# A change to a kernel

A Trainium2 kernel in raw Bass. Each change is traced through the code before it is run; then its result is given, and at the end why.

## The inputs

From the reference program:

~~~python
D_MODEL = 1024
BATCH = 1
SEQ = 512
DEPTH = 2
CHUNK = 64
N_MIXERS = 2
HEAD_DIM_GDN = 128
N_HEADS_GDN = D_MODEL // HEAD_DIM_GDN
GDN_DIM = N_HEADS_GDN * HEAD_DIM_GDN
CONV_K = 4
HEAD_DIM_FOX = 64
N_HEADS_FOX = D_MODEL // HEAD_DIM_FOX
FOX_DIM = N_HEADS_FOX * HEAD_DIM_FOX
Q_BLOCK = 128
N_GROUPS = 4
EXPERTS_PER_GROUP = 8
TOP_K = 2
D_EXPERT = D_MODEL // 4
EPS = 1e-6
kernel_name = 'hybrid_gdn_fox_hmoe_adaln'
_drawn_inputs = setup_inputs
def setup_inputs(seed: int = 0) -> dict:
    key = jax.random.key(seed)
    ks = jax.random.split(key, 24)
    nrm = lambda k, shape, s: jax.random.normal(k, shape, jnp.float32) * s
    n_a = (DEPTH + 1) // N_MIXERS
    n_b = DEPTH // N_MIXERS
    gdn_in = 4 * GDN_DIM + 2 * N_HEADS_GDN
    fox_in = 4 * FOX_DIM + N_HEADS_FOX
    dt = jnp.exp(jax.random.uniform(ks[7], (n_a, N_HEADS_GDN), jnp.float32,
                                    minval=math.log(1e-3), maxval=math.log(1e-1)))
    return {
        'x': nrm(ks[0], (BATCH, SEQ, D_MODEL), 1.0),
        'c': nrm(ks[1], (BATCH, D_MODEL), 1.0),
        'ada_w': nrm(ks[2], (DEPTH, D_MODEL, 6 * D_MODEL), 0.5 * D_MODEL ** -0.5),
        'ada_b': nrm(ks[3], (DEPTH, 6 * D_MODEL), 0.02),
        'gdn_w_in': nrm(ks[4], (n_a, D_MODEL, gdn_in), D_MODEL ** -0.5),
        'gdn_conv': nrm(ks[5], (n_a, CONV_K, 3 * GDN_DIM), CONV_K ** -0.5),
        'gdn_a_log': jnp.log(jax.random.uniform(ks[6], (n_a, N_HEADS_GDN), jnp.float32, minval=1.0, maxval=16.0)),
        'gdn_dt_bias': dt + jnp.log(-jnp.expm1(-dt)),
        'gdn_norm': 1.0 + nrm(ks[8], (n_a, HEAD_DIM_GDN), 0.02),
        'gdn_w_out': nrm(ks[9], (n_a, GDN_DIM, D_MODEL), GDN_DIM ** -0.5),
        'fox_w_in': nrm(ks[10], (n_b, D_MODEL, fox_in), D_MODEL ** -0.5),
        'fox_b_f': 3.0 + nrm(ks[11], (n_b, N_HEADS_FOX), 0.5),
        'fox_q_norm': 1.0 + nrm(ks[12], (n_b, HEAD_DIM_FOX), 0.02),
        'fox_k_norm': 1.0 + nrm(ks[13], (n_b, HEAD_DIM_FOX), 0.02),
        'fox_w_out': nrm(ks[14], (n_b, FOX_DIM, D_MODEL), FOX_DIM ** -0.5),
        'moe_w_group': nrm(ks[15], (DEPTH, D_MODEL, N_GROUPS), D_MODEL ** -0.5),
        'moe_b_group': nrm(ks[16], (DEPTH, N_GROUPS), 0.01),
        'moe_w_router': nrm(ks[17], (DEPTH, D_MODEL, N_GROUPS * EXPERTS_PER_GROUP), D_MODEL ** -0.5),
        'moe_b_router': nrm(ks[18], (DEPTH, N_GROUPS * EXPERTS_PER_GROUP), 0.01),
        'moe_w_gate_up': nrm(ks[19], (DEPTH, N_GROUPS, EXPERTS_PER_GROUP, D_MODEL, 2 * D_EXPERT), D_MODEL ** -0.5),
        'moe_w_down': nrm(ks[20], (DEPTH, N_GROUPS, EXPERTS_PER_GROUP, D_EXPERT, D_MODEL), D_EXPERT ** -0.5),
        'final_norm': 1.0 + nrm(ks[21], (D_MODEL,), 0.02),
    }
def setup_inputs(seed=0):
    import zlib
    import numpy as np
    out = dict(_drawn_inputs(seed))
    spreads = {}
    factors = {'gdn_norm': 6.449,
     'fox_b_f': 21.624,
     'fox_q_norm': 33.433,
     'fox_k_norm': 30.823,
     'moe_b_group': 30.096,
     'moe_b_router': 26.563,
     'final_norm': 7.515}
    for name, (base, spread) in spreads.items():
        noise = np.random.default_rng([zlib.crc32(name.encode()), seed]).standard_normal(out[name].shape)
        drawn = base * np.exp(spread * noise) if base else spread * noise
        out[name] = __import__('jax').numpy.asarray(drawn.astype(out[name].dtype))
    for name, factor in factors.items():
        out[name] = (out[name] * factor).astype(out[name].dtype)
    return out
~~~

## The kernel

This version passes the check below. Parts that the changes do not touch are left out, as marked.

~~~python
from contextlib import ExitStack
import numpy as np
import concourse.bass as bass
from concourse import mybir
F32 = mybir.dt.float32
F32R = mybir.dt.float32r
I32 = mybir.dt.int32
ALU = mybir.AluOpType
ACT = mybir.ActivationFunctionType
AX_X = mybir.AxisListType.X
P = 128
T, D = 512, 1024
NT, KD = T // P, D // P
H = 8
# ... lines 15 to 22 left out
ADA_PER_HEAD = 8
ADA_HEADS = 5
PIECES = ((), (0, 1), (2,), (3,), (4, 5), (6,), (7,))
NEG = -1e30
WO = 3 * NT
MIX_W = 16 * H // 2 + 16
C = 64
# ... lines 30 to 32 left out
FIRST = 5
# ... lines 34 to 36 left out
def expert_plan():
# ... lines 38 to 40 left out
    for n, b in enumerate(GROUPS):
        at = FIRST + 4 * n
# ... lines 43 to 61 left out
def ds(i, n):
    return bass.ds(i, n)
# ... lines 64 to 80 left out
def after(eng, sem, n):
    if not isinstance(n, int) or n > 0:
        eng.wait_ge(sem, n)
def build(nc, x, rows, ada_w, ada_b, gdn_w, gdn_ab, gdn_a_log, gdn_dt_bias, gdn_w_out,
          fox_w, fox_f, fox_b_f, fox_w_out, moe_rout_w, moe_rout_b, moe_w_gate_up, moe_w_down, final_norm, out):
    ctx = ExitStack()
    with ctx:
        def sb(name, shape, dt=F32):
            return ctx.enter_context(nc.sbuf_tensor(name, shape, dt))
        def sb_over(tensor_at, name, shape):
            return nc.alloc_sbuf_tensor_at(name, shape, F32R, offset=tensor_at)
        def sb_next():
            return -(-nc.sbuf_base // 32) * 32
# ... lines 94 to 103 left out
        x_at = sb_next()
        X = sb("X", [P, NT, D])
        hT_at = sb_next()
        hT = sb("hT", [P, KD, T])
        wr_at = sb_next()
        Wr = sb("Wr", [P, 4, KD, 512])
        hHi = sb_over(x_at, "hHi", [P, KD, T])
# ... lines 111 to 117 stand in the diff
        ident = sb("ident", [P, P])
        ones = sb("ones", [P, P])
        upto = sb("upto", [P, P])
        before = sb("before", [P, P])
# ... lines 122 to 146 left out
        eps_c = sb("eps_c", [P, 4])
        plan = sb("plan", [P, 3, NE])
# ... lines 149 to 155 stand in the diff
            def __call__(self, *shape, dt=None):
                n = int(np.prod(shape))
                v = arena[:, self.at:self.at + n]
                self.at += n
                assert self.at <= AR, self.at
# ... lines 161 to 168 left out
        OT = cv(KD, T)
        after_ot = cv.at
# ... lines 171 to 174 left out
        def first_item(a):
            rows_of = lambda slot: Wr[:, slot].rearrange("p k n -> p (k n)")
# ... lines 177 to 179 left out
        cv.at += 2
        qkv_at = cv.at
# ... lines 182 to 265 left out
        PS = [ctx.enter_context(nc.psum_tensor(f"PS{i}", [P, 512], F32)) for i in range(8)]
# ... lines 267 to 277 left out
        ada_part, first_rows_ok = sem("ada_part"), sem("first_rows_ok")
# ... lines 279 to 283 left out
        mix_w = sems("mix_w", 2)
# ... lines 285 to 289 left out
        h_hi, h_lo = sem("h_hi"), sem("h_lo")
        w_hi, w_lo, w_lo_pool = sem("w_hi"), sem("w_lo"), sem("w_lo_pool")
# ... lines 292 to 305 left out
        o_ps, osq_ok, osum_ok, sso_ps, ro_ok, ot_ok = (sem(n) for n in ("o_ps", "osq_ok", "osum_ok", "sso_ps", "ro_ok", "ot_ok"))
# ... lines 307 to 312 left out
        on_ok = sem("on_ok")
# ... lines 314 to 318 left out
        M = {n: sem(f"moe_{n}") for n in ("xt_ps", "xt", "gu_ps", "sg", "ac", "at_ps", "at", "dn_ps", "yo", "cp_g", "cp_s")}
# ... lines 320 to 331 left out
        def _(sp):
# ... lines 333 to 358 left out
            section_loads(gdn_w, 1, 1, mix_w[1])
            def expert_load(i, e, slot):
                load(up_rows[slot], moe_w_gate_up[i, ds(e, 1)].rearrange("a p n -> p (a n)"), moe_w[slot])
            def down_load(i, e, slot):
                load(down_w[slot], moe_w_down[i, ds(e, 1)].rearrange("a p n -> p (a n)"), moe_d[slot])
            def ada_loads(d, parts):
                for r in parts:
                    a = d * ADA_PER_HEAD + r
                    if a < 2:
                        sp.wait_ge(ada_ps, ADA_FIRST)
                    else:
                        sp.wait_ge(ada_part, a - 1)
# ... lines 371 to 378 left out
            def head_load(h, slot):
                sp.wait_ge(proj_ps, (h - 1) * 4)
                section_loads(gdn_w, h, slot, mix_w[slot])
            def out_load(w, nh, slot, s):
                load(Wr[:, slot].rearrange("p k n -> p (k n)"), w[nh], s)
            def after_projection(layer):
                sp.wait_ge((proj_ps, fpj_ps)[layer], 4 * H)
                out_load((gdn_w_out, fox_w_out)[layer], 1, 1, mix_w[1])
                if layer == 0:
                    load(X[:], x.rearrange("a (n p) d -> p (a n) d", p=P), x_in)
# ... lines 389 to 396 stand in the diff
            ada_loads(0, (0, 1))
            for d in range(H - 2):
                head_load(d + 2, d % 2)
                if d < ADA_HEADS:
                    ada_loads(d, range(2, ADA_PER_HEAD))
                if d + 1 < ADA_HEADS:
# ... lines 403 to 405 left out
            def sublayer_rows(layer):
                for s in range(2):
                    if layer == 0:
                        sp.wait_ge(ada_out[s], 16 * ADA_HEADS)
# ... lines 410 to 414 left out
                if layer == 0:
                    sp.wait_ge(ot_ok, H)
# ... lines 417 to 422 left out
                        load(modc[:, j, :], ada_row(6 + j)[0].rearrange("(k p) -> p k", p=P), modc_in, slow=True)
# ... lines 424 to 442 stand in the diff
                sp.wait_ge(r_ps, i + 1)
                down_load(i, 4, 4)
                for e in range(2, 4):
                    down_load(i, e, e)
# ... lines 447 to 449 left out
                for s in range(NI):
                    for p in range(FIRST, NP):
                        if ENDS[p - SLOTS] == s:
                            e = expert_at(p)
                            sp.wait_ge(m["gu_ps"], B + s + 1)
                            expert_load(i, e, p % SLOTS)
                    for p in range(FIRST, NP):
                        if ENDS[p - SLOTS] == s - 1:
                            e = expert_at(p)
                            sp.wait_ge(m["dn_ps"], B + s)
                            down_load(i, e, p % SLOTS)
                if i == 0:
                    for p in range(2):
                        sp.wait_ge(m["gu_ps"], max(ENDS[q] for q in ((28, 29), (30, 31))[p]) + 1)
                        section_loads(fox_w, p, p, mix_w[p])
# ... lines 465 to 467 left out
                def pair_of(j):
                    return [sp.value_load(item_i[0:1, ds(j * 2 + u, 1)], min_val=0, max_val=NE - 1) for u in range(2)]
                def up_more(e, u):
                    load(more_rows[u], moe_w_gate_up[i, ds(e, 1)].rearrange("a p n -> p (a n)"), more_up[u])
# ... lines 472 to 538 left out
        def _(pe):
            pairs = [0, 0]
            mm = nc.tensor.matmul
            tr = nc.tensor.transpose
            def tile(ap, n):
                return ap[:, n * P:n * P + P]
# ... lines 545 to 586 left out
            for i in range(2):
                for kk in range(2):
                    at = (2 * i + kk) * 4
# ... lines 590 to 597 left out
            def mm3(out_ap, a_hi, a_lo, b_hi, b_lo, k):
                mm(out_ap, a_hi, b_hi, start=(k == 0), stop=False)
                mm(out_ap, a_hi, b_lo, start=False, stop=False)
                return mm(out_ap, a_lo, b_hi, start=False, stop=(k == KD - 1))
            def project(s, slot, a, b):
                for f in range(a, b):
                    m, k = f // KD, f % KD
                    if m == 0:
                        if isinstance(s, int) and s < 2:
                            pe.wait_ge(w_lo_pool, KD * s + k + 1)
                        else:
                            pe.wait_ge(w_lo, (s - 2) * KD + (k + 1))
                    if m == 0 and isinstance(s, int) and s == 0:
                        pe.wait_ge(h_lo, k + 1)
# ... lines 612 to 621 left out
            mm(PS[5][:, 32:64], ones[:], la, start=True, stop=True).then_inc(decay_ps, 1)
            def ada_parts(d, parts):
                for r in parts:
                    slot = r % 2
                    if r == 4:
                        after(pe, ot_ok, d)
                    pe.wait_ge(ada_in[slot], (d * 6 + (2, 3, 5, 6)[r // 2]) * 16 if slot == 0 else (d * 4 + (r // 2 + 1)) * 16)
                    quarters((PS[2], PS[7])[r // 4], Dr[:, slot, :], r % 4).then_inc(ada_part, 1)
# ... lines 630 to 648 left out
            def delta(d, fill, par, more=True):
# ... lines 650 to 690 left out
                for n in range(NT):
                    last = mm(tile(PS[4], n), tile(kwn, n), tile(XiT, n), start=True, stop=True)
                last.then_inc(wt_ps, 1)
                for n in range(NT):
                    if n == 0:
                        pe.wait_ge(vb_ok, d + 1)
                    last = mm(PS[5][:, 0:P], tile(XiT, n), tile(vb, n), start=True, stop=(n == 0))
                    if n > 0:
# ... lines 699 to 701 left out
                        last = mm(PS[5][:, 0:P], tile(nWT, n), S, start=False, stop=True)
                    last.then_inc(vn_ps, 1)
                    fill(24 + 2 * n, 25 + 2 * n)
                    if n == 0:
                        after(pe, ot_ok, d)
                        pe.wait_ge(qg_ok, d + 1)
                    else:
                        mm(tile(PS[7], n), S, tile(qg, n), start=True, stop=False)
                    pe.wait_ge(vn_ok, d * 4 + (n + 1))
                    last = mm(tile(PS[7], n), vnew[:, n % 2, :], tile(qkT, n), start=(n == 0), stop=True)
                    if n < NT - 1:
                        last = mm(PS[6][:, 0:P], tile(kdec_k, n), vnew[:, n % 2, :], start=True, stop=True)
# ... lines 714 to 716 left out
                    fill(25 + 2 * n, 26 + 2 * n)
                if more:
# ... lines 719 to 737 stand in the diff
            project(0, 0, KD, 4 * KD)
            front(0)
            def step(s, slot):
                delta(s - 1, lambda a, b: project(s, slot, a, b), 1 - slot)
            step(1, 1)
            with pe.Fori(0, 2) as j:
                step(j * 2 + 2, 0)
# ... lines 745 to 767 stand in the diff
                        if u == NT + 2:
                            narrow(2 * layer + 1, [0], routW[:, layer], NG + NE)
                narrow(2 * layer + 1, [1], routW[:, layer], NG + NE)
                rows_turned(layer, NT - 1)
                narrow(2 * layer + 1, [2, 3], routW[:, layer], NG + NE).then_inc(r_ps, 1)
# ... lines 773 to 780 left out
            def experts(i):
# ... lines 782 to 784 left out
                mm(PS[5][:, 0:(NT + 1) * NE], before[:], both, start=True, stop=False)
                for a in range(NT):
                    last = mm(PS[5][:, (a + 1) * NE:(NT + 1) * NE], ones[:],
                              both[:, a * NE:(a + 1) * NE].unsqueeze(1).to_broadcast([P, NT - a, NE]), start=False, stop=(a == NT - 1))
                last.then_inc(r_rank, 1)
                def slot_products(part, c0, c1, cols_of):
                    pe.wait_ge(r_pos, 4 * i + 1 + part)
                    for u in range(2 * NT):
                        last = mm(PS[5][:, 256 + c0:256 + c1], place[:, u, :], cols_of[:, u, 0:c1 - c0], start=(u == 0), stop=(u == 2 * NT - 1))
# ... lines 794 to 799 left out
                def gate_up_parts(out_bank, rows_t, w):
                    for k in range(KD):
                        at = rows_t[:, k % 4, C * (k // 4):C * (k // 4) + C]
# ... lines 803 to 811 left out
                def gate_up_two(out_bank, rows_t, ws):
                    for k in range(KD):
                        for g in range(2):
                            for b in range(2):
                                at = C * (k // 4) + 32 * b
# ... lines 817 to 819 left out
                def down_two(out_bank, act_t, ws):
                    for k in range(2):
                        for g in range(2):
                            for b in range(2):
                                at = C * k + 32 * b
# ... lines 825 to 846 left out
                def down(e):
                    u = e % 2
                    pe.wait_ge(m["at"], B + e + 1)
# ... lines 850 to 879 left out
                with pe.If(n_p > 0):
                    with pe.Fori(0, n_p) as j:
# ... lines 882 to 894 left out
                            down_parts(PS[6 + u], acT[u], Dr[:, u, :]).then_inc(more_pe, 1)
# ... lines 896 to 902 stand in the diff
            for n in range(NT):
# ... lines 904 to 907 left out
            def gate_sums():
                pe.wait_ge(decay_dve, 6)
                w16 = 2 * H
                for n in range(NT):
                    for a in range(n + 1):
                        last = mm(tile(PS[5], n)[0:w16, :], lf[:, a * w16:(a + 1) * w16], (upto if a == n else ones)[:],
                                  start=(a == 0), stop=(a == n))
                last.then_inc(decay_ps, 1)
            def project_pair(p, slot, a, b):
                for f in range(a, b):
                    m, k = f // KD, f % KD
# ... lines 919 to 925 stand in the diff
                               hHi[:, k, :], hLo[:, k, :], k)
                    if k == KD - 1:
                        last.then_inc(fpj_ps, 1)
            def attend(p, fill):
                pe.wait_ge(fev, p * 4 + 2)
                mm(PS[7][:], halves[:], sqr[0], start=True, stop=True).then_inc(fs_ps, 1)
                mm(PS[5][:], halves[:], sqr[1], start=True, stop=True).then_inc(fs_ps, 1)
# ... lines 933 to 938 left out
                def scores(qt):
                    w = (qt + 1) * P
                    if qt == 0:
                        pe.wait_ge(qkh_ok, p * 2 + 2)
                    else:
                        pe.wait_ge(sc_ok, p * 8 + 2 * qt)
                    for a in range(2):
                        mm(PS[2 + a][:, 0:w], tile(qh, qt)[64 * a:64 * a + 64, :], kh[64 * a:64 * a + 64, 0:w],
                           start=True, stop=True).then_inc(sc_ps, 1)
                scores(0)
                for qt in range(NT):
                    fill(*((7, 10), (12, 16), (18, 21), (24, 28))[qt])
                    for a in range(2):
                        u = 2 * qt + a
# ... lines 953 to 957 left out
                        if qt > 0:
                            pe.wait_ge(pt_ok, p * 8 + (u - 1))
                        for n in range(qt + 1):
                            last = tr(tile(PS[4 + a], n), tile(pS[a], n), ident[:])
                        last.then_inc(pt_ps, 1)
                    if qt < NT - 1:
                        scores(qt + 1)
                    fill(*((10, 12), (16, 18), (21, 24), (28, 32))[qt])
                    if qt == 0:
                        after(pe, on_ok, p)
                    pe.wait_ge(pt_ok, p * 8 + (2 * qt + 2))
                    for n in range(qt + 1):
                        for a in range(2):
                            last = mm(tile(PS[6], qt)[64 * a:64 * a + 64, :], vS[:, n, 64 * a:64 * a + 64], tile(pT[a], n),
                                      start=(n == 0), stop=(n == qt))
                    last.then_inc(pv_ps, 1)
            hT_ready(2, NT - 1)
            for k in range(KD + 2):
                if k < KD:
                    mm(PS[6][:, (NT - 1) * 2 * H:NT * 2 * H], tile(hT[:, k, :], NT - 1), fW[:, k, :],
# ... lines 978 to 984 left out
            def pair_step(s, slot):
                attend(s - 1, lambda a, b: project_pair(s, slot, a, b))
            pair_step(1, 1)
# ... lines 988 to 995 stand in the diff
            pairs = [0, 0]
# ... lines 997 to 999 left out
            def cp(dst, src):
                return nc.scalar.copy(dst, src)
# ... lines 1002 to 1007 left out
            def weights_hi(slot, pieces):
                for k in pieces:
                    cp(Whi[:, slot * KD + k, :], Wr[:, slot, k, :]).then_inc(w_hi, 1)
            def h_parts(phase):
# ... lines 1012 to 1016 left out
                for k in range(KD):
                    cp(hHi[:, k, :], hT[:, k, :]).then_inc(h_hi, 1)
# ... lines 1019 to 1034 left out
            def take_tile(phase, n):
# ... lines 1036 to 1042 left out
                cp(hT[:, 0:4, n * P:n * P + P], PS[2 + 2 * (n % 2)][:].rearrange("p (k j) -> p k j", k=4)).then_inc(n_ta, 1)
# ... lines 1044 to 1055 left out
            act.wait_ge(mix_w[0], 16)
            weights_hi(0, range(KD))
            act.wait_ge(n_h, NT)
            for k in range(KD):
                act.wait_ge(h_mod, k + 1)
                cp(hHi[:, k, :], hT[:, k, :]).then_inc(h_hi, 1)
# ... lines 1062 to 1072 left out
            def take_product(s, m):
                act.wait_ge(proj_ps, s * 4 + (m + 1))
                if m == 2:
                    act.wait_ge(conv_ok, s * 3 + 1)
# ... lines 1077 to 1083 stand in the diff
                link(ins)
                link(A(lnk, ssk, ACT.Ln, bias=eps_ap))
                A(rk, lnk, ACT.Exp, scale=-0.5)
                A(irk, lnk, ACT.Exp, scale=0.5).then_inc(rk_ok, 1)
                act.wait_ge(diff_ok, d + 1)
                A(dT, dT, ACT.Exp).then_inc(dT_ok, 1)
                A(egB, PS[2][:], ACT.Exp).then_inc(egb_ok, 1)
                if not isinstance(d, int) or d > 0:
                    head_norm(d - 1)
                A(sqq, qkv[0], ACT.Square, scale=0.128)
                take_gate(d, par)
                take(0)
                act.wait_ge(x1_ps, d + 1)
                cp(Xi, PS[6][:]).then_inc(x1_ok, 1)
                for l in range(1, LEVELS):
                    act.wait_ge(p_ps, d * 6 + l)
                    cp(Pp, PS[4][:]).then_inc(p_ok, 1)
                    if l == 4:
                        take(1)
                    if w_n is not None:
# ... lines 1104 to 1109 stand in the diff
                cp(nWT, PS[4][:]).then_inc(wt_ok, 1)
                take(2)
                ada_item(d, 1)
                for n in range(NT):
                    act.wait_ge(vn_ps, d * 4 + (n + 1))
                    nc.scalar.mul(vnew[:, n % 2, :], PS[5][:, 0:P], rb[:, n:n + 1]).then_inc(vn_ok, 1)
                    silus(s, gate_s[par], n)
                act.wait_ge(o_ps, d + 1)
                A(osq, PS[7][:], ACT.Square).then_inc(osq_ok, 1)
                log_exp_tables()
# ... lines 1120 to 1123 left out
            def take_gate(d, par):
                act.wait_ge(proj_ps, d * 4 + 4)
                cp(gate_s[par], PS[1][:]).then_inc(ev_pj, 1)
# ... lines 1127 to 1136 left out
                    A(qkv[2], qkv[2], ACT.Silu).then_inc(sq_ok, 1)
            def ada_item(d, i):
# ... lines 1139 to 1146 stand in the diff
                    act.wait_ge(mix_w[1], 16)
                    weights_hi(1, range(KD))
# ... lines 1149 to 1151 left out
            step(1, 1, 2)
            with act.Fori(0, 2) as j:
                link.enter(j, 6)
# ... lines 1155 to 1164 stand in the diff
                norm(2 * i + 1)
                act.wait_ge(r_both, 2 * i + 2)
                link(A(gidx, gidx, ACT.Exp))
                A(e21, e21, ACT.Exp).then_inc(r_e, 1)
                def silu(e, u):
                    act.wait_ge(m["gu_ps"], e + (B + 1))
                    if not isinstance(e, int) or e >= 2:
                        act.wait_ge(m["ac"], e + (B - 1))
                    A(sg[u], PS[u][:, 0:P], ACT.Silu).then_inc(m["sg"], 1)
                def act_turned(e, u):
                    act.wait_ge(m["at_ps"], e + (B + 1))
                    if not isinstance(e, int) or e >= 2:
                        act.wait_ge(m["dn_ps"], e + (B - 1))
                    cp(acT[u], PS[4][:, 0:P]).then_inc(m["at"], 1)
                def step(e, q):
                    silu(e, q % 2)
                    if not isinstance(e, int) or e >= 1:
                        act_turned(e - 1, (q + 1) % 2)
                for e in range(0, 5):
                    step(e, e % 4)
                with act.Fori(0, 7) as j:
                    for q in range(4):
                        e0 = 5 + q
                        step(j * 4 + e0, e0 % 4)
                for e in range(33, NI):
                    step(e, e % 4)
                act_turned(NI - 1, 1)
                log_exp_tables()
                if i == 0:
                    act.wait_ge(mix_w[0], MIX_W + 16)
# ... lines 1195 to 1200 left out
                with act.If(n_p > 0):
                    with act.Fori(0, n_p) as j:
# ... lines 1203 to 1206 left out
                        for u in range(2):
                            act.wait_ge(more_pe, jj * 8 + (13 + 2 * u))
                            cp(acT[u], PS[4][:, 0:P]).then_inc(more_act, 1)
# ... lines 1210 to 1219 left out
            def take_pair(p, m):
                act.wait_ge(fpj_ps, p * 4 + (m + 1))
                if m < 2:
# ... lines 1223 to 1225 left out
                    ins = cp(qkr[m], PS[m][:])
                elif m == 2:
                    after(act, vt_ps, p)
                    ins = cp(vT, PS[0][:])
# ... lines 1230 to 1233 left out
            def attend(p, take, par, w_n=None):
                act.wait_ge(fs_ps, p * 2 + 1)
                rsqrt(sqr[0], PS[7][:], 1.0 / 64, eps_c[:, 3:4]).then_inc(fr_ok, 1)
                act.wait_ge(fs_ps, p * 2 + 2)
                rsqrt(sqr[1], PS[5][:], 1.0 / 64, 0.0).then_inc(fr_ok, 1)
                act.wait_ge(vt_ps, p + 1)
                after(act, pv_ps, p * 4)
                cp(vS.rearrange("p n c -> p (n c)"), PS[4][:]).then_inc(vs_ok, 1)
                if w_n is not None:
                    act.wait_ge(mix_w[par], MIX_W + w_n * 16)
                for qt in range(NT):
                    w = (qt + 1) * P
                    for a in range(2):
                        u = 2 * qt + a
                        act.wait_ge(sc_ok, p * 8 + (u + 1))
                        after(act, pt_ps, p * 8 + (u - 1))
                        A(pS[a][:, 0:w], sS[a][:, 0:w], ACT.Exp, bias=nmx[:, u:u + 1],
                          accum_out=rsum[:, u:u + 1]).then_inc(pr_ok, 1)
                    if qt == 0:
                        take(0)
                    if w_n is not None:
                        weights_hi(par, (2 * qt,))
                    for a in range(2):
                        u = 2 * qt + a
                        act.wait_ge(pt_ps, p * 8 + (u + 1))
                        if a == 0:
                            after(act, pv_ps, p * 4 + qt)
                        cp(pT[a][:, 0:w], PS[4 + a][:, 0:w]).then_inc(pt_ok, 1)
                    if qt > 0:
# ... lines 1263 to 1268 stand in the diff
                    act.wait_ge(mix_w[1], MIX_W + 16)
                    weights_hi(1, range(KD))
            def pair_step(s, slot, w_n=None):
                attend(s - 1, lambda m: take_pair(s, m), 1 - slot, w_n)
            pair_step(1, 1, 2)
            with act.Fori(0, 2) as j:
                link.enter(j, 4)
                pair_step(j * 2 + 2, 0, j + 2)
# ... lines 1277 to 1284 stand in the diff
        def _(dve):
            pairs = [0, 0]
# ... lines 1287 to 1340 left out
            dve.wait_ge(n_ta, NT)
            for k in range(KD):
# ... lines 1343 to 1349 stand in the diff
            h_parts(0)
            dve.wait_ge(ab_ps, KD)
# ... lines 1352 to 1366 left out
            TT(kdecay, egl, gc, ALU.subtract).then_inc(decay_dve, 1)
# ... lines 1368 to 1370 left out
            def hcol(ap, d):
                return over(ap[:, ds(d * NT, NT)])
# ... lines 1373 to 1386 left out
            def exponents(d):
                dve.wait_ge(gb_ps, d + 1)
                for n in range(NT):
                    cs = slice(n * P, n * P + P)
                    ins = STT(out=dT[:, cs], in0=PS[2][:, cs], scalar=gc[:, ds(d * NT + n, 1)], in1=negtri[:],
                              op0=ALU.subtract, op1=ALU.add)
                ins.then_inc(diff_ok, 1)
            def ada_item(d, i):
                dve.wait_ge(ada_part, d * ADA_PER_HEAD + 4 * (i + 1))
                after(dve, ada_out[i], d * 16)
                TT(ada_acc[:, i, :], (PS[2], PS[7])[i][:, 0:ADA_W], ada_bias[:, i, :], ALU.add).then_inc(ada_rowok, 1)
            def head_out(d, par):
# ... lines 1399 to 1405 stand in the diff
                link(TT(rb, rk, beta[:, ds(d * NT, NT)], ALU.mult))
# ... lines 1407 to 1424 left out
                if not isinstance(d, int) or d > 0:
                    head_out(d - 1, 1 - par)
                for l in range(1, LEVELS):
# ... lines 1428 to 1433 left out
                    if l in (3, 6) and (not isinstance(d, int) or d < ADA_HEADS):
                        ada_item(d, l // 3 - 1)
# ... lines 1436 to 1442 stand in the diff
                           ALU.subtract).then_inc(w_lo, 1)
# ... lines 1444 to 1447 left out
                for n in range(NT - 1):
# ... lines 1449 to 1451 left out
                    else:
                        dve.wait_ge(s_ok, d * 3 + n)
                        STT(out=S, in0=S, scalar=egl[:, ds(d * NT + n, 1)], in1=PS[6][:, 0:P],
# ... lines 1455 to 1464 left out
            delta(0, 1, 0)
            with dve.Fori(0, 2) as j:
                link.enter(j, 2 * (4 + 3 * (CONV - 1)))
# ... lines 1468 to 1477 stand in the diff
                link(TS(modq[:, layer, 1, :], modq[:, layer, 1, :], 1.0, None, ALU.add))
                dve.wait_ge(slots_ps, 4 * layer + 1)
                TT(routB[:, layer, :], routB[:, layer, :], PS[3][:, 0:NG + NE], ALU.add)
                for k in range(KD):
                    ins = TS(routW[:, layer, k, :], routW[:, layer, k, :], modq[:, layer, 1, k:k + 1], None, ALU.mult)
                ins.then_inc(r_pos, 1)
                dve.wait_ge(x_in, 16 * (layer + 2))
                dve.wait_ge(gate_in, 48 * layer + 16)
                for u in range(2 * NT):
                    nh, n = u // NT, u % NT
                    cs = slice(nh * 512, nh * 512 + 512)
                    dve.wait_ge(wo_ps, layer * 2 * NT + u + 1)
                    if u > 0:
                        dve.wait_ge(wo_ok, layer * WO + u)
                    link(TT(ymul, PS[u % 2][:], gateB[:, cs], ALU.mult))
                    TT(X[:, n, cs], X[:, n, cs], ymul, ALU.add).then_inc(wo_ok, 1)
                    if u == NT:
                        scale_one(phase)
                    if u > NT:
                        take_tile(phase, u - NT - 1)
                    if NT < u < 2 * NT - 1:
                        h_tile(phase, u - NT - 1)
                    if u == 2 * NT - 2:
                        h_tile(phase, 2)
                take_tile(phase, NT - 1)
                h_tile(phase, NT - 1)
            def route(i):
# ... lines 1505 to 1531 left out
                TT(e21, m2, m1, ALU.subtract).then_inc(r_both, 1)
# ... lines 1533 to 1649 left out
            def experts(i):
# ... lines 1651 to 1669 left out
                def step(e, q, more=True, y_n=None):
                    product(e, q % 2)
                    if not isinstance(e, int) or e >= 1:
                        if more:
                            rows(e + 1, (q + 1) % 2)
                        result(e - 1, (q + 1) % 2, y_free(e - 1) if isinstance(e, int) else y_n)
# ... lines 1676 to 1758 left out
            STT(out=lf, in0=tf1, scalar=0.0, in1=tf2, op0=ALU.min, op1=ALU.subtract).then_inc(decay_dve, 1)
            dve.wait_ge(decay_ps, 2)
            TS(cumn[0:2 * H, :], PS[5][0:2 * H, :], -1.0, None, ALU.mult).then_inc(decay_dve, 1)
            def attend(p):
                dve.wait_ge(fr_ok, p * 2 + 1)
                STT(out=qh, in0=qkr[0], scalar=cols[:, 105:106], in1=sqr[0], op0=ALU.mult, op1=ALU.mult).then_inc(qkh_ok, 1)
                dve.wait_ge(fr_ok, p * 2 + 2)
                STT(out=kh, in0=qkr[1], scalar=cols[:, 106:107], in1=sqr[1], op0=ALU.mult, op1=ALU.mult).then_inc(qkh_ok, 1)
                for qt in range(NT):
                    w = (qt + 1) * P
                    for a in range(2):
                        u = 2 * qt + a
                        dve.wait_ge(sc_ps, p * 8 + (u + 1))
                        if qt == 0:
                            dve.wait_ge(cbt_ok, p * 2 + (a + 1))
                        after(dve, pr_ok, p * 8 + (u - 1))
                        dve.sem_inc(dve_passed, 1)
                        link(nc.vector.tensor_tensor_reduce(out=sS[a][:, 0:w], in0=PS[2 + a][:, 0:w],
                                                            in1=cbT[a][:, offs[qt]:offs[qt] + w], scale=1.0, scalar=3 * NEG,
                                                            op0=ALU.add, op1=ALU.max, accum_out=mx[:, u:u + 1]))
                        TS(nmx[:, u:u + 1], mx[:, u:u + 1], -1.0, None, ALU.mult).then_inc(sc_ok, 1)
                    for a in range(2):
                        u = 2 * qt + a
# ... lines 1782 to 1787 stand in the diff
                dve.wait_ge(sgt_ok, p + 1)
                dve.wait_ge(pv_ps, p * 4 + 4)
                TT(OT[:, ds(p, 1), :].rearrange("p a t -> p (a t)"), PS[6][:], sgate, ALU.mult).then_inc(on_ok, 1)
            attend(0)
            with dve.Fori(1, H) as p:
# ... lines 1793 to 1798 stand in the diff
            combine(1)
        @block.gpsimd
        def _(pool):
# ... lines 1802 to 1832 left out
            def weights_lo(slot, n, pieces=range(KD)):
                for k in pieces:
                    pool.wait_ge(w_hi, n + (k + 1))
                    at = ds(slot * KD + k, 1)
                    if not isinstance(slot, int):
                        passed()
                    g.tensor_tensor(Wlo[:, at, :], Wr[:, 0:2].rearrange("p s k n -> p (s k) n")[:, at, :], Whi[:, at, :],
                                    ALU.subtract).then_inc(w_lo_pool, 1)
# ... lines 1841 to 1844 left out
            def head_rows(s):
# ... lines 1846 to 1850 left out
                g.tensor_copy(lah, la[:, ds(s * NT, NT)]).then_inc(row_ok, 1)
            def delta(d, s, par):
                if s is not None:
                    head_rows(s)
                pool.wait_ge(at_ok, d + 1)
                passed()
                for l in range(1, LEVELS):
                    g.tensor_tensor(t4(nt[l]), t4(aT), negmask[:, l:l + 1, :].to_broadcast([P, NT, P]), ALU.mult).then_inc(nt_ok, 1)
# ... lines 1859 to 1866 left out
            def experts(i):
# ... lines 1868 to 1885 left out
                def take(e, u):
                    g.tensor_copy(gidx_i[:, u, :], slot_g[:, ds(e, 1)]).then_inc(m["cp_g"], 1)
# ... lines 1888 to 1894 left out
                def put(e, q, y_n):
# ... lines 1896 to 1899 left out
                    g.tensor_copy(sidx[:, u, :], slot_i[:, ds(e, 1)]).then_inc(m["cp_s"], 1)
# ... lines 1901 to 1919 left out
                def gather_more(j, u):
                    g.tensor_copy(gidx_i[:, u, :], slot_g[:, ds(j * 2 + (u + NI), 1)]).then_inc(more_cp[i], 1)
                def scatter_more(j, u):
                    g.tensor_copy(sidx[:, 2 + u, :], slot_i[:, ds(j * 2 + (u + NI), 1)]).then_inc(more_cp[i], 1)
# ... lines 1924 to 1938 left out
                with pool.If(n_p > 0):
                    with pool.Fori(0, n_p) as j:
# ... lines 1941 to 1967 left out
            for r in range(NE):
                g.memset(plan[:, 0, r:r + 1], float(BASE[r]))
# ... lines 1970 to 1977 stand in the diff
                for a in range(2):
                    for qt in range(NT):
                        w = (qt + 1) * P
# ... lines 1981 to 1994 stand in the diff
    g = {}
# ... lines 1996 to 2040 left out
~~~

## The check

Each version is built for the chip and then run in the instruction-level simulator with its race detector on. The run must end, and the outputs must be finite and agree with the reference within bounds. A version can fail by a data race, a semaphore race, a deadlock, NaN or inf, wrong values, a read of memory that it has not written, or a refusal by the build. The simulator fills memory that was never written with NaN and refuses most reads of bytes that still belong to an earlier tile. The race detector takes semaphore waits and drains, with what follows from them, as order. Queue order serves between TensorE's matmuls and transposes, except in the row-tile case below; on another engine it does not order a compute instruction's write after an earlier compute instruction's read, whatever the distance. It also counts as data races, when nothing orders them, two engines on one PSUM bank and 32-partition quadrant, reads included; two matmuls from different row tiles of one tiling mode into one bank and quadrant; and two Pool instructions in which different Q7 cores both read or both write the same 16 partitions, the cores being counted from each operand's start partition. A wait on an engine's compute instruction covers its earlier compute instructions. Most reads of SBUF or PSUM bytes last written under another tensor's name are refused, padding included.

## Change 1, to the kernel above

~~~diff
--- before.py
+++ after.py
@@ -111,7 +111,9 @@
         hLo = sb_over(hT_at, "hLo", [P, KD, T])
         Wlo = sb_over(wr_at, "Wlo", [P, 2 * KD, 512])
         Whi = sb_over(wr_at + 2 * KD * 512 * 4, "Whi", [P, 2 * KD, 512])
+        dr_at = sb_next()
         Dr = sb("Dr", [P, 2, 2048])
+        outHi = sb_over(dr_at, "outHi", [P, KD, T])
         shift_scale = sb("shift_scale", [P, 2, D])
         shiftB, scaleB = shift_scale[:, 0, :], shift_scale[:, 1, :]
         gateB = sb("gateB", [P, D])
@@ -149,7 +151,9 @@
         firsts = sb("firsts", [P, NE])
         jump = sb("jump", [P, FIRST])
         AR = 33 * 512
+        arena_at = sb_next()
         arena = sb("arena", [P, AR])
+        outLo = sb_over(arena_at, "outLo", [P, KD, T])
         class Carve:
             def __init__(self, at=0):
                 self.at = at
@@ -389,8 +393,6 @@
                 else:
                     sp.wait_ge(x_out, 16 * NT)
                     load(X[:], x_rows.rearrange("(n p) d -> p n d", p=P), x_in)
-                for e in (0, 4):
-                    expert_load(layer, e, e)
             def first_out_load():
                 sp.wait_ge(proj_ps, 4 * 7)
                 out_load(gdn_w_out, 0, 0, mix_w[0])
@@ -424,19 +426,19 @@
             def experts(i):
                 m = M
                 B = i * NI
-                if i == 0:
-                    sp.wait_ge(ada_part, ADA_PER_HEAD * ADA_HEADS)
-                for e in range(2):
-                    down_load(i, e, e)
                 sp.wait_ge(wo_ps, i * 2 * NT + NT)
-                expert_load(i, 3, 3)
+                for e in (3, 4):
+                    expert_load(i, e, e)
                 for n in range(NT):
                     sp.wait_ge(n_h, 4 * (2 * i + 1) + n + 1)
                     load(h_rows[i][n * P:n * P + P, :], hrow[n % 2], hr_out[n % 2])
                     if n == 1:
                         sp.wait_ge(wo_ps, (i + 1) * 2 * NT)
-                        expert_load(i, 1, 1)
-                        expert_load(i, 2, 2)
+                        expert_load(i, 0, 0)
+                        down_load(i, 0, 0)
+                for e in (1, 2):
+                    expert_load(i, e, e)
+                down_load(i, 1, 1)
                 sp.wait_ge(wo_ok, i * WO + 2 * NT)
                 for g in range(2):
                     load(gate_halves[C * g:C * g + C, :], ada_row(i * 6 + 5)[0, 512 * g:512 * g + 512].partition_broadcast(C), gate_in)
@@ -719,19 +721,23 @@
                     front(d + 1)
                 pe.wait_ge(osum_ok, d + 1)
                 mm(PS[6][:], ones[:], osq, start=True, stop=True).then_inc(sso_ps, 1)
-            def out_part(layer, w_sem, ready, fills):
+            def out_product(layer, nh, n, k):
+                pe.wait_ge(h_lo, (2 * layer + 1) * KD + k + 1)
+                if layer == 0:
+                    pe.wait_ge(w_lo, (H - 2 + nh) * KD + k + 1)
+                else:
+                    pe.wait_ge(w_lo_pool, (H + 2 + nh) * KD + k + 1)
+                return mm3(PS[(nh * NT + n) % 2][:], tile(outHi[:, k, :], n), tile(outLo[:, k, :], n),
+                           Whi[:, nh * KD + k, :], Wlo[:, nh * KD + k, :], k)
+            def out_part(layer, fills):
                 def fill(a, b):
                     for f in range(2 * (KD - 1) * a // fills, 2 * (KD - 1) * b // fills):
                         u, k = f // (KD - 1), f % (KD - 1)
                         if f == 0:
-                            pe.wait_ge(ready, H - 2)
-                            pe.wait_ge(w_sem[0], (layer + 1) * MIX_W)
                             out_banks_free(layer, 1)
                         if f == KD - 1:
                             out_banks_free(layer, 0)
-                        if f == KD - 2:
-                            pe.wait_ge(ready, H - 1)
-                        mm(PS[u][:], tile(OT[:, k, :], u), Wr[:, 0, k, :], start=(k == 0), stop=False)
+                        out_product(layer, 0, u, k)
                 return fill
             def out_banks_free(layer, less):
                 pe.wait_ge(ev_pj if layer == 0 else fev, 4 * H - less)
@@ -745,23 +751,21 @@
                 step(j * 2 + 3, 1)
             step(6, 0)
             step(7, 1)
-            delta(H - 1, out_part(0, mix_w, ot_ok, 4 * KD), 1, more=False)
-            def out_projection(layer, w_sem, ready, ready_n):
+            delta(H - 1, out_part(0, 4 * KD), 1, more=False)
+            def out_projection(layer):
                 pe.wait_ge(modq_in, 32 * (layer + 1))
                 for k in range(KD):
                     last = mm(PS[3][:, 0:NG + NE], modq[:, layer, 0, k:k + 1].to_broadcast([P, P]), routW[:, layer, k, :],
                               start=(k == 0), stop=(k == KD - 1))
                 last.then_inc(slots_ps, 1)
-                pe.wait_ge(ready, ready_n)
                 base = layer * WO
                 for nh in range(2):
-                    pe.wait_ge(w_sem[nh], (layer + 1) * MIX_W)
                     for n in range(NT):
                         u = nh * NT + n
                         if u >= 2:
                             pe.wait_ge(wo_ok, base + u - 1)
                         for k in range(KD - 1 if u < 2 else 0, KD):
-                            last = mm(PS[u % 2][:], tile(OT[:, k, :], n), Wr[:, nh, k, :], start=(k == 0), stop=(k == KD - 1))
+                            last = out_product(layer, nh, n, k)
                         last.then_inc(wo_ps, 1)
                         if u > NT:
                             rows_turned(layer, u - NT - 1)
@@ -896,7 +900,7 @@
                 with pe.Else():
                     pe.nop()
                 pe.nop()
-            out_projection(0, mix_w, ot_ok, H)
+            out_projection(0)
             experts(0)
             pe.wait_ge(y_in[0], 32 * 2)
             busy(3)
@@ -919,7 +923,7 @@
                     if m == 0:
                         pe.wait_ge(w_lo_pool, p * KD + (2 * KD + k + 1))
                     if m == 0 and isinstance(p, int) and p == 0:
-                        pe.wait_ge(h_lo, KD + k + 1)
+                        pe.wait_ge(h_lo, 2 * KD + k + 1)
                     if k == 0:
                         after(pe, fev, p * 4 + (m - 1))
                     last = mm3(PS[m % 2][:], Whi[:, slot * KD + k, m * P:m * P + P], Wlo[:, slot * KD + k, m * P:m * P + P],
@@ -988,8 +992,8 @@
             with pe.Fori(0, 3) as j:
                 pair_step(j * 2 + 2, 0)
                 pair_step(j * 2 + 3, 1)
-            attend(H - 1, out_part(1, mix_w, on_ok, 4 * KD))
-            out_projection(1, mix_w, on_ok, H)
+            attend(H - 1, out_part(1, 4 * KD))
+            out_projection(1)
             experts(1)
         @block.scalar
         def _(act):
@@ -1077,7 +1081,15 @@
                 else:
                     after(act, conv_ok, s * 3 + (-1 if m == 1 else 0))
                 cp(cin[m % 2][:, CONV - 1:], PS[m % 2][:]).then_inc(ev_pj, 1)
-            def delta(d, s, take, par, w_n=None):
+            def out_hi(layer, h):
+                if layer == 0:
+                    act.wait_ge(ada_part, ADA_PER_HEAD * ADA_HEADS)
+                    act.wait_ge(ot_ok, h + 1)
+                else:
+                    act.wait_ge(on_ok, h + 1)
+                at = ds(h, 1)
+                cp(outHi[:, at, :], OT[:, at, :]).then_inc(h_hi, 1)
+            def delta(d, s, take, par, w_n=None, heads=()):
                 act.wait_ge(k_ps, d + 1)
                 for n in range(NT):
                     ins = A(aT[:, n * P:n * P + P], PS[3][:, n * P:n * P + P], ACT.Square, accum_out=ssk[:, n:n + 1])
@@ -1104,6 +1116,8 @@
                         if l == 1:
                             act.wait_ge(mix_w[par], w_n * 16)
                         weights_hi(par, PIECES[l])
+                    if 2 < l < 3 + len(heads):
+                        out_hi(0, heads[l - 3])
                     if l == 4:
                         ada_item(d, 0)
                 act.wait_ge(wt_ps, d + 1)
@@ -1139,8 +1153,8 @@
                 if not isinstance(d, int) or d < ADA_HEADS:
                     act.wait_ge(ada_rowok, d * 2 + (i + 1))
                     act.dma_start(ada_rows[ds(d * 2 + (2 + i), 1)].rearrange("a j c -> (a j) c"), ada_acc[0:97:32, i, :]).then_inc(ada_out[i], 16)
-            def step(s, slot, w_n=None):
-                delta(s - 1, s, lambda m: take_product(s, m), (slot + 1) % 2, w_n)
+            def step(s, slot, w_n=None, heads=()):
+                delta(s - 1, s, lambda m: take_product(s, m), (slot + 1) % 2, w_n, heads)
             for m in range(3):
                 take_product(0, m)
                 if m == 1:
@@ -1155,10 +1169,11 @@
                 step(j * 2 + 2, 0, j + 2)
                 step(j * 2 + 3, 1, j + 3)
                 link.leave(2)
-            step(6, 0, 4)
-            step(7, 1)
-            delta(7, None, lambda m: None, 1)
+            step(6, 0, 4, (0, 1, 2))
+            step(7, 1, 5, (3, 4, 5))
+            delta(7, None, lambda m: None, 1, 5, (6,))
             head_norm(7)
+            out_hi(0, 7)
             def experts(i):
                 m = M
                 B = i * NI
@@ -1263,6 +1278,8 @@
                         take(qt)
                     if w_n is not None:
                         weights_hi(par, (2 * qt + 1,))
+                    if qt == 1 and (not isinstance(p, int) or p > 0):
+                        out_hi(1, p - 1)
             for m in range(4):
                 take_pair(0, m)
                 if m == 1:
@@ -1277,8 +1294,9 @@
                 pair_step(j * 2 + 3, 1, j + 3)
                 link.leave(2)
             pair_step(6, 0, 4)
-            pair_step(7, 1)
-            attend(7, lambda m: None, 1)
+            pair_step(7, 1, 5)
+            attend(7, lambda m: None, 1, 5)
+            out_hi(1, 7)
             experts(1)
             norm(4)
         @block.vector
@@ -1343,7 +1361,7 @@
                 TS(hT[:, k, :], hT[:, k, :], modc[:, 1, k:k + 1], modc[:, 0, k:k + 1], ALU.mult, ALU.add).then_inc(h_mod, 1)
             def h_parts(phase):
                 for k in range(KD):
-                    dve.wait_ge(h_hi, phase // 2 * KD + k + 1)
+                    dve.wait_ge(h_hi, phase * KD + k + 1)
                     dve.wait_ge(ab_ps, phase // 2 * KD + k + 1)
                     TT(hLo[:, k, :], hT[:, k, :], hHi[:, k, :], ALU.subtract).then_inc(h_lo, 1)
             hn = lambda ap: ap.rearrange("p (h n) -> p n h", h=H)
@@ -1399,7 +1417,11 @@
                 dve.wait_ge(ro_ok, d + 1)
                 link(STT(out=rB, in0=PS[7][:], scalar=cols[:, 104:105], in1=rB, op0=ALU.mult, op1=ALU.mult))
                 TT(OT[:, ds(d, 1), :].rearrange("p a t -> p (a t)"), rB, gate_s[par], ALU.mult).then_inc(ot_ok, 1)
-            def delta(d, s, par, split=True):
+            def out_lo(layer, h):
+                dve.wait_ge(h_hi, h + ((2 * layer + 1) * KD + 1))
+                at = ds(h, 1)
+                TT(outLo[:, at, :], OT[:, at, :], outHi[:, at, :], ALU.subtract).then_inc(h_lo, 1)
+            def delta(d, s, par, heads=()):
                 product = lambda n, m: PS[4 + n // 2][:, (n % 2) * 256 + m * P:(n % 2) * 256 + m * P + P]
                 dve.wait_ge(rk_ok, d + 1)
                 TT(kdk, rk, kdecay[:, ds(d * NT, NT)], ALU.mult)
@@ -1436,7 +1458,9 @@
                     if l == 2:
                         dve.wait_ge(v_ps, d + 1)
                         TT(t4(vb), t4(PS[3][:]), over(irk), ALU.mult).then_inc(vb_ok, 1)
-                    for k in PIECES[l] if split else ():
+                    if 2 < l < 3 + len(heads):
+                        out_lo(0, heads[l - 3])
+                    for k in PIECES[l]:
                         dve.wait_ge(w_hi, d * KD + (2 * KD + k + 1))
                         at = ds((d % 2) * KD + k, 1)
                         TT(Wlo[:, at, :], Wr[:, 0:2].rearrange("p s k n -> p (s k) n")[:, at, :], Whi[:, at, :],
@@ -1468,10 +1492,11 @@
                 delta(j * 2 + 1, j * 2 + 2, 1)
                 delta(j * 2 + 2, j * 2 + 3, 0)
                 link.leave(2)
-            delta(H - 3, H - 2, 1)
-            delta(H - 2, H - 1, 0, split=False)
-            delta(H - 1, None, 1, split=False)
+            delta(H - 3, H - 2, 1, (0, 1, 2))
+            delta(H - 2, H - 1, 0, (3, 4, 5))
+            delta(H - 1, None, 1, (6,))
             head_out(H - 1, 1)
+            out_lo(0, H - 1)
             def out_projection(layer):
                 phase = 2 * layer + 1
                 dve.wait_ge(modq_in, 32 * (layer + 1))
@@ -1782,6 +1807,8 @@
                         dve.wait_ge(pr_ok, p * 8 + (u + 1))
                         link(nc.vector.reciprocal(rinv[:, u:u + 1], rsum[:, u:u + 1]))
                         TS(pS[a][:, 0:w], pS[a][:, 0:w], rinv[:, u:u + 1], None, ALU.mult).then_inc(pn_ok, 1)
+                if not isinstance(p, int) or p > 0:
+                    out_lo(1, p - 1)
                 dve.wait_ge(fev, p * 4 + 4)
                 link(TS(eg, eg, 1.0, None, ALU.add))
                 nc.vector.reciprocal(sgate, eg).then_inc(sgt_ok, 1)
@@ -1793,6 +1820,7 @@
                 link.enter(p - 1, 17)
                 attend(p)
                 link.leave(H - 1)
+            out_lo(1, H - 1)
             out_projection(1)
             route(1)
             experts(1)
@@ -1970,8 +1998,8 @@
                 ins = g.memset(plan[:, 1, r:r + 1], float(CAP[r]))
             ins.then_inc(consts, 1)
             experts(0)
-            weights_lo(0, H * KD)
-            def attend(p, split=True):
+            weights_lo(0, (H + 2) * KD)
+            def attend(p):
                 pool.wait_ge(cb_in, p * 16 + 16)
                 after(pool, sc_ok, p * 8)
                 passed()
@@ -1981,14 +2009,11 @@
                         last = g.affine_select(out=cbT[a][:, offs[qt]:offs[qt] + w], in_=cbS[:, a, 0:w], pattern=[[-1, w]],
                                                compare_op=ALU.is_ge, fill=NEG, base=qt * P, channel_multiplier=1)
                     last.then_inc(cbt_ok, 1)
-                if split:
-                    weights_lo(p % 2, p * KD + (H + 2) * KD)
-            weights_lo(1, (H + 1) * KD)
+                weights_lo(p % 2, p * KD + (H + 4) * KD)
+            weights_lo(1, (H + 3) * KD)
             attend(0)
-            with pool.Fori(1, H - 2) as p:
+            with pool.Fori(1, H) as p:
                 attend(p)
-            for p in range(H - 2, H):
-                attend(p, split=False)
             experts(1)
 def laid_out(a):
     by_k = lambda w, lead: w.reshape(lead + (KD, P, w.shape[-1]))
~~~

### Trace

**Step 1. The diff, hunk by hunk.**
- `outHi` [P, KD, T] is placed over `Dr`, and `outLo` over the start of `arena`.
- SP: the early `expert_load` of slots 0 and 4 is removed. Loads 3 and 4 now follow `wo_ps` NT, and loads 0, 1, 2 and downs 0, 1 follow all of `wo_ps`.
- PE: `out_product` replaces the F32 product with `mm3` into PS[0]/PS[1]. It waits on `h_lo` and on `w_lo` or `w_lo_pool`. The `ready` waits go.
- PE: `project_pair` waits for `h_lo` from 2*KD.
- ACT: `out_hi` is new. `delta` gets `heads`, the weight splits run to w_n 5, and `attend` calls `out_hi(1, p - 1)` at qt 1.
- DVE: `h_parts` waits with `phase * KD`. `out_lo` is new, in `delta` and in `attend`, and `split` is removed.
- Pool: the `weights_lo` bases move by 2*KD, and the loop runs over all p.

**Step 2. Space and operands.** `Dr` is 2*2048*4 = 16384 bytes per partition and `outHi` is 8*512*4 = 16384, so it fits exactly. `outLo` takes 8*512 of the arena's 33*512 words. No tensor grows. In `mm3` the stationary operand is a 128-column tile and the moving one has 512 columns, which is one bank by the Trainium skill's PSUM page. `outHi` and `outLo` are written under their own names by `cp(outHi[:, at, :], ...)` and `TT(outLo[:, at, :], ...)` before PE reads them.

**Step 3. Does `outLo` clobber something other than `OT`?** The carving before `OT = cv(KD, T)` is left out. If `OT` is at arena offset 0, `out_lo` subtracts in place, and ACT's read of OT comes first through `dve.wait_ge(h_hi, ...)`. The placement cannot be read here, so nothing rests on it.

**Step 4. `w_hi` and `w_lo` counts.** Layer 0 now makes 10 sets of 8 on `w_hi`: eight heads and two halves of the output weight. DVE at d=6 waits from 6*8+16+1 = 65, the ninth set; at d=7 from 73. On `w_lo` d=0 gives 1..8, d=6 gives 49..56 and d=7 gives 57..64. PE waits (6+nh)*8+k+1, so 49 and up or 57 and up. These agree. For `mix_w[0]`, w_n 5 means 80 = MIX_W, four heads plus one output load. Fox head 0 starts at (H+2)*KD = 80, as `weights_lo(0, (H + 2) * KD)` has it. On `w_lo_pool`, 16 from layer 0 plus 64 for eight pairs gives 80 = (H+2)*KD, PE's base for nh=0. The counts close.

**Step 5. `h_hi` and `h_lo` counts.** The order is 8 for the first projection, 8 for output 0, 8 for fox, 8 for output 1. `out_lo` waits h+9 in layer 0 and h+25 in layer 1. `project_pair` waits 17 and up. `out_product` waits 9+k and 25+k. Each value names the right producer; what remains is when that producer runs.

**Step 6. Is `Dr` free when `outHi` is written?** In layer 0, `act.wait_ge(ada_part, ADA_PER_HEAD * ADA_HEADS)` covers all 40 reads by PE. In layer 1 ACT has waited on PE's fox products, which PE issues after `experts(0)`. Downs 0 and 1 reload only after `sp.wait_ge(wo_ps, (i + 1) * 2 * NT)`. By the printed lines, that closes.

**Step 7. Layer 0: can the last `delta` stall?** In delta(7) the fill f=6 is u=0, k=6 and waits `h_lo` 15, which is `out_lo(0, 6)` at l=3. With fills=4*KD=32, f = 14*a//32, so f=6 is reached when b is 16. The level fills are among lines left out, so whether b=16 comes before `p_ps` of level 3 is not visible. Left open.

**Step 8. Layer 1: the same question with printed fills.** PE runs `attend(H - 1, out_part(1, 4 * KD))`, p=7. Its order is:
- `scores(0)`, raising `sc_ps` to 7*8+2 = 58;
- qt=0: `fill(7, 10)` covers f from 14*7//32 = 3 to 14*10//32 = 4, so f=3; transposes; `scores(1)`, raising `sc_ps` to 60; `fill(10, 12)` covers f=4;
- qt=1: `fill(12, 16)` covers f from 168//32 = 5 to 224//32 = 7, so f=5 and f=6.

f=5 is u=0, k=5 and waits `h_lo` 24+6 = 30, which is head 5, produced in DVE's attend(6). f=6 is u=0, k=6 and waits `h_lo` 24+7 = 31. The 31st increment is `out_lo(1, 6)`.

**Step 9. Where is `out_lo(1, 6)` issued?** DVE's `attend(p)` has `if not isinstance(p, int) or p > 0: out_lo(1, p - 1)` at the indentation of `for qt in range(NT):`. It therefore runs once, after all four qt trips of attend(7). The qt=2 trip starts with `dve.wait_ge(sc_ps, p * 8 + (u + 1))` at u=4, which is 61.

**Step 10. Who raises `sc_ps` to 61?** Only `scores(2)` on PE, called by `if qt < NT - 1: scores(qt + 1)` in the qt=1 trip. That call stands after `fill(12, 16)` in the same trip. PE's stream stops at the wait for `h_lo` 31. DVE stops at `sc_ps` 61, before it can issue `out_lo(1, 6)`. Each waits on the other.

Could ACT or another increment break the cycle? ACT's `out_hi(1, 6)` at qt 1 raises `h_hi`, not `h_lo`; only DVE's `h_parts` and `out_lo` raise `h_lo` in the printed lines, and the counts in step 5 leave no spare. The removed code waited at f=KD-2 for `on_ok` H-1 = 7, which the end of DVE's attend(6) gives, so that wait needed nothing from attend(7).

**Step 11. Earlier trips.** For p<7 the fill is `project_pair`, which waits `h_lo` only for pair 0, so no such cycle exists before p=7. ACT's wait `on_ok` p in attend(p) is met by the end of DVE's attend(p-1).

**Step 12. Remaining hunks.** The move of load 4 to after `wo_ps` NT is safe only if slot 4's bytes hold the nh=0 weights or are otherwise free; the `up_rows` map is left out. That would be a possible race, not a visible one.

**Step 13. Weighing.** The PE and DVE cycle in the last fox attend follows from printed lines and holds on every schedule. The open points in steps 3, 7 and 12 rest on lines left out and rank below it. The forecast is a hang in layer 1: PE waiting for `h_lo` 31 in `fill(12, 16)`, DVE waiting for `sc_ps` 61.

Verdict before the run: it deadlocks (chance of passing: 3 in 100).

### Result

The version deadlocked.

~~~text
DeadlockException: Deadlock detected!
simulate(): machine quiescent with 5 timeline(s) still parked — deadlock:
  Core 0: PE waits for DVE, DVE waits for PE.
  The program has branches, so an instruction said to be still to come may never run.
  Core 0: PE is stuck at I-7438 (EventSemaphore, just before kernel.py:601): h_lo (Sem142) is 30 and must be >= 31. DVE I-13135 (TensorTensor, kernel.py:1423) adds 1 on each pass of its loop, and DVE is stuck in that loop at I-13072; 1 more instruction would add to it.
  Core 0: DVE is stuck at I-13072 (EventSemaphore, just before kernel.py:1801): sc_ps (Sem202) is 60 and must be >= 61. PE I-7451 (Matmult, kernel.py:950) would add 1, but comes 10 instructions after I-7438, where PE is stuck; 3 more instructions would add to it.
  Core 0: ACT is stuck at I-10848 (EventSemaphore, just before kernel.py:1005): pt_ps (Sem206) is 58 and must be >= 59. PE I-7445 (Matmult, kernel.py:965) would add 1, but comes 6 instructions after I-7438, where PE is stuck; 5 more instructions would add to it.
  Core 0: SP is stuck at I-1301 (DMACopy, kernel.py:339): wo_ps (Sem188) is 8 and must be >= 12. PE I-7548 (Matmult, kernel.py:603) would add 1, but comes 89 instructions after I-7438, where PE is stuck; 7 more instructions would add to it.
  Core 0: PL is stuck at I-14589 (EventSemaphore, just before kernel.py:1867): w_hi (Sem143) is 155 and must be >= 156. ACT I-10852 (TensorCopy, kernel.py:1005) would add 1, but comes 3 instructions after I-10848, where ACT is stuck; 4 more instructions would add to it.
~~~

## Trying a fix

Steps 8 to 10 found it: PE lacks `h_lo` 31, DVE `sc_ps` 61. ACT's line adds that `out_hi(1, 6)` also stands behind `pt_ps` 59, which PE raises after that fill. Repair both: `out_hi` in trip qt 0, `out_lo` before DVE's trip qt 2.

~~~diff
--- before.py
+++ after.py
@@ -1279,5 +1279,5 @@
                     if w_n is not None:
                         weights_hi(par, (2 * qt + 1,))
-                    if qt == 1 and (not isinstance(p, int) or p > 0):
+                    if qt == 0 and (not isinstance(p, int) or p > 0):
                         out_hi(1, p - 1)
             for m in range(4):
@@ -1808,6 +1808,6 @@
                         link(nc.vector.reciprocal(rinv[:, u:u + 1], rsum[:, u:u + 1]))
                         TS(pS[a][:, 0:w], pS[a][:, 0:w], rinv[:, u:u + 1], None, ALU.mult).then_inc(pn_ok, 1)
-                if not isinstance(p, int) or p > 0:
-                    out_lo(1, p - 1)
+                    if qt == 1 and (not isinstance(p, int) or p > 0):
+                        out_lo(1, p - 1)
                 dve.wait_ge(fev, p * 4 + 4)
                 link(TS(eg, eg, 1.0, None, ALU.add))
~~~

At the end of qt 0 ACT needs only `pt_ps` 58, already reached, and `on_ok` 7 from DVE's attend(6). DVE then issues `out_lo(1, 6)` before waiting for `sc_ps` 61, so `h_lo` reaches 31. No count changes. The remaining risk is a fault hidden behind the hang, in the last projection or the expert loads; layer 0 ran through the same forms, so a pass is likely. Chance of passing: 83 in 100.

The patched version passed the check.

The run confirms that both moves together end the hang and that no further fault lay behind it in this check; the version was not run on a chip. The patch cures the fault: the two producers are issued earlier, with no wait added and no part of the change given up. The moved loads and the dropped `split` ran only as parts of the whole, so neither is proven alone.

## Why change 1 failed

An in-order stream cannot reach an increment that stands behind its own unmet wait, so waits on two or more engines that form a ring never end unless some other increment meets one of them. The rule is read from the code; the Trainium skill's page on debugging hangs names unsatisfiable semaphore waits as a cause, so a chip would hang too (not run). Before the change the filler read `OT` directly, behind `on_ok`, whose needed count came from the trip before.

The trace in hindsight. The forecast was right, and steps 8 to 10 decided it. Step 10 was incomplete: it noted that ACT's `out_hi(1, 6)` raises `h_hi`, not `h_lo`, but not that this call itself stood behind a wait on PE, so that moving `out_lo` alone would not have been enough.

Steps 3, 7 and 12 rested on left-out lines and were left open. Step 7's possible stall did not happen, since the failing run reached the last fox attend. The patched version keeps the overlays of step 3 and the loads of step 12 and passes, which settles both for the check only.

To carry over. When filler matmuls in one engine's loop start to wait on a product that other engines make in the same iteration, check for each trip that runs this filler (here the last one) that every producer in the chain is issued before its engine waits on anything standing behind that filler.
